# A change to a kernel

A Trainium2 kernel in raw Bass. Each change is traced through the code before it is run; then its result is given, and at the end why.

## The inputs

From the reference program:

~~~python
D_MODEL = 1024
BATCH = 1
SEQ = 512
DEPTH = 1
D_MIX = D_MODEL
GLA_WIDTH = D_MIX // 2
GLA_HEADS = 4
GLA_DV = GLA_WIDTH // GLA_HEADS
GLA_DK = GLA_DV // 2
GLA_KW = GLA_HEADS * GLA_DK
GLA_GATE_RANK = 16
GLA_TAU = 16.0
GLA_CHUNK = 64
ATT_WIDTH = D_MIX - GLA_WIDTH
ATT_HEADS = 8
ATT_HD = ATT_WIDTH // ATT_HEADS
ROT_DIM = ATT_HD // 4
ROPE_THETA = 500000.0
DILATED_PATTERNS = ((128, 1), (512, 4), (2048, 16))
ATT_BLOCK = 128
D_FF = 2816
EPS = 1e-6
IN_SIZES = (GLA_KW, GLA_KW, GLA_WIDTH, GLA_WIDTH, GLA_GATE_RANK, ATT_WIDTH, ATT_WIDTH, ATT_WIDTH)
D_IN = GLA_KW * 2 + GLA_WIDTH * 2 + GLA_GATE_RANK + ATT_WIDTH * 3
kernel_name = "hymba_gla_dilated_macaron_layer"
_drawn_inputs = setup_inputs
def setup_inputs(seed: int = 0) -> dict:
    key = jax.random.key(seed)
    ks = jax.random.split(key, 20)
    f32 = jnp.float32
    def nrm(k, shape, fan_in):
        return jax.random.normal(k, shape, f32) * (fan_in ** -0.5)
    def gain(k, shape):
        return 1.0 + 0.02 * jax.random.normal(k, shape, f32)
    x = jax.random.normal(ks[0], (BATCH, SEQ, D_MODEL), f32)
    positions = jnp.broadcast_to(jnp.arange(SEQ, dtype=jnp.int32)[None, :], (BATCH, SEQ))
    return {
        "x": x,
        "positions": positions,
        "ffn1_norm": gain(ks[1], (DEPTH, D_MODEL)),
        "ffn1_w1": nrm(ks[2], (DEPTH, D_MODEL, D_FF), D_MODEL),
        "ffn1_w3": nrm(ks[3], (DEPTH, D_MODEL, D_FF), D_MODEL),
        "ffn1_w2": nrm(ks[4], (DEPTH, D_FF, D_MODEL), D_FF),
        "mix_norm": gain(ks[5], (DEPTH, D_MODEL)),
        "w_in": nrm(ks[6], (DEPTH, D_MODEL, D_IN), D_MODEL),
        "gla_w_a2": nrm(ks[7], (DEPTH, GLA_GATE_RANK, GLA_KW), GLA_GATE_RANK),
        "gla_b_a": 0.01 * jax.random.normal(ks[8], (DEPTH, GLA_KW), f32),
        "gla_out_norm": gain(ks[9], (DEPTH, GLA_WIDTH)),
        "att_out_norm": gain(ks[10], (DEPTH, ATT_WIDTH)),
        "w_out": nrm(ks[11], (DEPTH, D_MIX, D_MODEL), D_MIX),
        "ffn2_norm": gain(ks[12], (DEPTH, D_MODEL)),
        "ffn2_w1": nrm(ks[13], (DEPTH, D_MODEL, D_FF), D_MODEL),
        "ffn2_w3": nrm(ks[14], (DEPTH, D_MODEL, D_FF), D_MODEL),
        "ffn2_w2": nrm(ks[15], (DEPTH, D_FF, D_MODEL), D_FF),
        "final_norm": gain(ks[16], (D_MODEL,)),
    }
def setup_inputs(seed=0):
    import zlib
    import numpy as np
    out = dict(_drawn_inputs(seed))
    spreads = {}
    factors = {'ffn1_norm': 4.655,
     'gla_b_a': 25.91,
     'gla_out_norm': 156.916,
     'att_out_norm': 87.273,
     'ffn2_norm': 25.359,
     'final_norm': 23.348}
    for name, (base, spread) in spreads.items():
        noise = np.random.default_rng([zlib.crc32(name.encode()), seed]).standard_normal(out[name].shape)
        drawn = base * np.exp(spread * noise) if base else spread * noise
        out[name] = __import__('jax').numpy.asarray(drawn.astype(out[name].dtype))
    for name, factor in factors.items():
        out[name] = (out[name] * factor).astype(out[name].dtype)
    return out
~~~

## The kernel

This version passes the check below. Parts that the changes do not touch are left out, as marked.

~~~python
import math
from contextlib import ExitStack
import numpy as np
import concourse.bass as bass
from concourse import mybir
F32 = mybir.dt.float32
F32R = mybir.dt.float32r
I32 = mybir.dt.int32
U32 = mybir.dt.uint32
ALU = mybir.AluOpType
ACT = mybir.ActivationFunctionType
P = 128
D = 1024
S = 512
KC = D // P
ST = S // P
D_FF = 2816
FT = D_FF // P
PARTS = ((0, 12), (12, 22))
GLA_W, GLA_H, GLA_DV, GLA_DK, GLA_KW, GLA_RANK, CHUNK = 512, 4, 128, 64, 256, 16, 64
ATT_W, ATT_H, HD, ROT = 512, 8, 64, 16
# ... lines 22 to 26 left out
T_GQ, T_GK, T_GR, T_AQ, T_AK, T_GA = 0, 2, 4, 8, 9, 16
UP_W, A_W, V_W = 2 * D, 2 * D, 4 * S
FFN_UNITS = FT + 2 * KC
FFN_TILES = 2 * FT + 2 * KC
MIX_UNITS = 4 + 2 + 2 + 4 + 4
GA_COLS = 32
MIX_TILES = 1 + 16 + 8 + 8
# ... lines 34 to 40 stand in the diff
PAIRS = KC // 2
QUAD = 4 * P
B22_AT, B21_AT, B11_AT, B12_AT = 0, QUAD, 2 * QUAD, 3 * QUAD
UP_AT = {(0, 0): B11_AT, (0, 1): B12_AT, (1, 0): B21_AT, (1, 1): B22_AT}
G_FFN1, G_MIX, G_FFN2, G_FINAL, G_GLA, G_ATT, G_BA = 0, 8, 16, 24, 32, 36, 40
N_GAINS = 42
# ... lines 47 to 53 left out
HALF = S // 2
# ... lines 55 to 59 left out
GLA_BANKS = (0, 1, 4, 5)
ATT_BANKS = (6, 2, 3, 7)
# ... lines 62 to 68 left out
def layer_program(nc, xw_dram, positions, gains_in, up1, down1, w_proj, w_ga, w_v, w_a2, w_o, up2, down2,
                  const_in, masks_in, final_gain, out):
    ctx = ExitStack()
    with ctx:
        def sb(name, shape, dt=F32, scope=ctx):
            return scope.enter_context(nc.sbuf_tensor(name, shape, dt))
        def sem(name):
            return ctx.enter_context(nc.semaphore(name))
        def ffn_hidden(n):
            scope = ExitStack()
            g_hi = sb(f"g_hi{n}", [P, PARTS[0][1], S], F32R, scope)
            g_lo = sb(f"g_lo{n}", [P, PARTS[0][1], S], F32R, scope)
            scope.close()
            return g_hi, g_lo
# ... lines 83 to 89 left out
        v_gla = sb("v_gla", [P, ST, GLA_W], F32, mix_low)
# ... lines 91 to 106 left out
        h_hi, h_lo = h_both[:, 0, :, :], h_both[:, 1, :, :]
        w_hi = [sb(f"w_hi{j}", [P, UP_W], F32R) for j in range(2)]
        w_lo = [sb(f"w_lo{j}", [P, UP_W], F32R) for j in range(2)]
# ... lines 110 to 119 left out
        rstd_tok = sb("rstd_tok", [P, ST])
        nrm = sb("nrm", [P, 3, ST])
# ... lines 122 to 124 left out
        rope_c = sb("rope_c", [P, S])
        rope_s = sb("rope_s", [P, S])
        ones_r = sb("ones_r", [P, P], F32R)
        ang, turn, part = rope_c, snap_gate[0], snap_gate[1]
        ident = const[:, C_ID:C_ID + P]
        ones = const[:, C_ONE:C_ONE + P]
        def ffn_memory(n):
            scope = ExitStack()
            gate = sb(f"gate{n}", [P, S], F32, scope)
            prod = sb(f"prod{n}", [P, S], F32, scope)
            above = ExitStack()
            sums = sb(f"tok_sums{n}", [P, PAIRS, 2, 4, S // 2], F32R, above)
# ... lines 137 to 143 stand in the diff
            return (*hidden_mem[n], gate, prod), token if n == 2 else None
        tok_sums = {}
        ffn_mem = {1: ffn_memory(1)[0]}
        mix = ExitStack()
        gt.append([gt1_0, sb("gt1_1", [P, S], F32, mix)])
# ... lines 149 to 159 left out
        k_tok = sb("k_tok", [P, 2 * ST, P], F32, late)
        k_blocks = sb("k_blocks", [P, 2 * ST, P], F32, late)
# ... lines 162 to 176 left out
        ffn_mem[2], (x_tok, tok_sq, tok_ms, x_blocks) = ffn_memory(2)
        spare_chunk = PARTS[0][1] - 1
        att_sum_halves = h_hi[:, 5, :], h_lo[:, 5, :]
        sum_halves = [(hidden_mem[n][0][:, spare_chunk, :], hidden_mem[n][1][:, spare_chunk, :]) for n in (1, 1, 2)]
        ps = [ctx.enter_context(nc.psum_tensor(f"bank{b}", [P, S], F32)) for b in range(8)]
# ... lines 182 to 184 left out
        warm_zero = sem("warm_zero")
        pos_landed = sem("pos_landed")
        w_in = [sem(f"w_in{j}") for j in range(2)]
        first_round = sem("first_round")
        first_split = sem("first_split")
# ... lines 190 to 204 left out
        w_round = sem("w_round")
        w_split = sem("w_split")
# ... lines 207 to 219 left out
        tile_done = sem("tile_done")
# ... lines 221 to 223 left out
        h_round = sem("h_round")
        h_ready = sem("h_ready")
# ... lines 226 to 285 left out
        gla_spread_done = sem("gla_spread_done")
        og_rows = sem("og_rows")
        gla_half = sem("gla_half")
        unit_done = sem("unit_done")
        gain_landed = sem("gain_landed")
        x_turned = sem("x_turned")
# ... lines 292 to 297 stand in the diff
        tok_root = sem("tok_root")
        tok_rstd = sem("tok_rstd")
        fin_last = sem("fin_last")
        ag_done = sem("ag_done")
        ag_out = sem("ag_out")
        u_done = sem("u_done")
# ... lines 304 to 309 left out
        def first_cols(k):
            return slice(2 * k * P, 2 * (k + 1) * P)
        U_MIX, U_FFN2 = FFN_UNITS, FFN_UNITS + MIX_UNITS
        T_MIX, T_FFN2 = FFN_TILES, FFN_TILES + MIX_TILES
        U_LAST = 2 * FFN_UNITS + MIX_UNITS - KC
        N_UNITS = U_LAST + LAST_UNITS
        T_LAST = 2 * FFN_TILES + MIX_TILES - KC
# ... lines 317 to 321 left out
        def slot_of(u):
            return first_half[u] % 2
# ... lines 324 to 333 left out
        def last_bank(t, half):
            return ps[(4 + 2 * t + half) % 8]
# ... lines 336 to 347 left out
        def head_tiles(p):
            return (o_hi[:, p, :], o_lo[:, p, :]) if p < 2 else (h_hi[:, 4 + p, :], h_lo[:, 4 + p, :])
# ... lines 350 to 355 left out
        def strips(s):
            out, at = [], 0
            for i in ATT_TILES[s % PER_PAIR]:
                out.append((i, slice(at, at + P * (i + 1))))
# ... lines 360 to 462 left out
        def _(act):
# ... lines 464 to 668 left out
            U, T = U_MIX - 1, T_MIX
# ... lines 670 to 742 left out
            def scale_scalar(s):
                act.wait_ge(rden_done, s + 1)
                for e in range(2):
                    if on_scalar(s, e):
                        for i, cols in strips(s):
                            q = stat(s, i, e)
                            strip = probs[s % PROB_BUFS][e][:, cols]
                            ins = nc.scalar.activation(strip, strip, ACT.Copy, scale=rden[:, q:q + 1])
                        ins.then_inc(act_scaled, 1)
# ... lines 752 to 762 left out
            def high_heads(p):
                act.wait_ge(pv_done, PER_PAIR * (p + 1))
                nc.scalar.activation(sq_att[p], ps[6 + p % 2][:], ACT.Square).then_inc(att_squared, 1)
                nc.scalar.activation(head_tiles(p)[0], ps[6 + p % 2][:], ACT.Copy,
                                     scale=gains[:, G_ATT + p, :]).then_inc(att_round, 1)
# ... lines 768 to 796 left out
            nc.scalar.activation(rstd[:], ps[7][:], ACT.Ln, bias=const[:, C_EPS:C_EPS + 1],
                                 scale=1.0 / ATT_W).then_inc(att_ln, 1)
            act.wait_ge(att_ln, 1)
            nc.scalar.activation(rstd[:], rstd[:], ACT.Exp, scale=-0.5).then_inc(att_rstd, 1)
            UO, TO = U + 13, T + 25
# ... lines 802 to 818 left out
            nc.scalar.activation(credit[:], credit[:], ACT.Sqrt)
            for v in range(2, LAST_UNITS):
                for move in MOVES_BEFORE[v]:
                    move_blocks(move)
                act.wait_ge(unit_done, v - 1)
# ... lines 824 to 840 stand in the diff
                cols = slice(q * HALF, q * HALF + HALF)
                nc.scalar.activation(x_tok[:, ST - 1, cols], ffn_mem[2][3][:, cols], ACT.Copy,
                                     scale=nrm[:, 1, ST - 1:ST]).then_inc(fin_last, 1)
            act.wait_ge(fin_last, 2)
            act.dma_start(out[ST - 1][:, HALF:S], x_tok[:, ST - 1, HALF:S]).then_inc(stored, 16)
            act.wait_ge(fin_done, 2 * ST)
            act.dma_start(out[ST - 1][:, S + HALF:D], x_tok[:, ST - 1, S + HALF:D]).then_inc(stored, 16)
        @block.vector
        def _(dve):
            def split(u, i, size):
                dve.wait_ge(w_round, first_half[u] + 1 + 2 * i)
                nc.vector.tensor_tensor(w_lo[slot_of(u)][:, 0:size], raw[u % 2][:, 0:size],
                                        w_hi[slot_of(u)][:, 0:size].bitcast(F32), ALU.subtract).then_inc(w_split, 1)
            def quads(cols):
                return cols.rearrange("p (a f) -> p a f", f=2 * P)
            def add_blocks(u):
# ... lines 857 to 859 left out
                if s:
                    dve.wait_ge(w_split, first_half[sevens[s - 1]] + 2)
                a22, a21 = quads(r[:, B22_AT:B22_AT + QUAD]), quads(r[:, B21_AT:B21_AT + QUAD])
                a11, a12 = quads(r[:, B11_AT:B11_AT + QUAD]), quads(r[:, B12_AT:B12_AT + QUAD])
                nc.vector.tensor_tensor(spare(0, 2), a22, a21, ALU.add).then_inc(w_sums, 1)
                nc.vector.tensor_tensor(spare(4, 6), a11, a21, ALU.add).then_inc(w_sums, 1)
                dve.wait_ge(w_sums, 4 * s + 2)
                nc.vector.tensor_tensor(spare(2, 4), spare(0, 2), a11, ALU.add).then_inc(w_sums, 1)
                dve.wait_ge(w_sums, 4 * s + 3)
                nc.vector.tensor_tensor(spare(6, 8), spare(2, 4), a12, ALU.add).then_inc(w_sums, 1)
            def low_half(m):
# ... lines 871 to 874 left out
                s, hi, lo = sevens.index(u), w_hi[m % 2], w_lo[m % 2]
                if side == 0:
# ... lines 877 to 879 left out
                    dve.wait_ge(w_round, m + 1)
                else:
                    dve.wait_ge(w_round, m + 1)
# ... lines 883 to 885 left out
                nc.vector.tensor_tensor(quads(lo[:, at:at + 2 * QUAD]), spare(4 * side, 4 * side + 4),
                                        quads(hi[:, at:at + 2 * QUAD]).bitcast(F32), ALU.subtract).then_inc(w_split, 1)
# ... lines 888 to 899 left out
            def low_h(count, m, col):
                dve.wait_ge(h_round, count + 1)
                nc.vector.scalar_tensor_tensor(h_lo[:, m, :], x[:, m, 0:S], gains[:, col + m, :],
                                               h_hi[:, m, :].bitcast(F32), ALU.mult, ALU.subtract).then_inc(h_ready, 1)
            def clear_sums():
                nc.vector.memset(sumsq[:], 0.0).then_inc(sq_added, 1)
            def add_square(layer, m):
                dve.wait_ge(sq_done, 8 * (layer - 1) + m + 1)
                dve.wait_ge(sq_added, 9 * (layer - 1) + m + 1)
                nc.vector.tensor_tensor(sumsq[:], sumsq[:], square[:], ALU.add).then_inc(sq_added, 1)
# ... lines 910 to 913 left out
            def root_of_tokens(n, factor):
                dve.wait_ge(rstd_done, n + 1)
                for t in range(ST):
                    tok = slice(t * P, (t + 1) * P)
                    ins = nc.vector.tensor_tensor_reduce(out=sumsq[:, tok], in0=rstd[:, tok], in1=ident, scale=factor,
                                                         scalar=0.0, op0=ALU.mult, op1=ALU.add,
                                                         accum_out=rstd_tok[:, t:t + 1])
                ins.then_inc(tok_diag, 1)
# ... lines 922 to 947 left out
            def ffn(layer, base, tbase, g_hi, g_lo, gate, prod, next_gain):
                gb = FT * (layer // 2)
                for kind, u0, t0, n, a in ffn_phases(base, tbase):
# ... lines 951 to 1029 left out
                    def down(i, j):
                        m = 2 * i + j
                        dve.wait_ge(tile_done, t0 + m + 1)
# ... lines 1033 to 1035 left out
                        nc.vector.scalar_tensor_tensor(x[:, m, 0:S], prod[:], 0.5, x[:, m, 0:S],
                                                       ALU.mult, ALU.add).then_inc(tile_out, 1)
# ... lines 1038 to 1045 left out
                    if kind == "up":
                        if a == 0:
                            if layer:
                                low_squares(NORM[layer])
                                mean_square(NORM[layer], ps[6][:], D, rstd[:])
# ... lines 1051 to 1060 left out
                    for j in range(2):
                        if j and layer == 0 and a:
                            dve.wait_ge(ga_in, 16)
                            nc.vector.tensor_tensor(w_gate[:], raw_ga[:],
                                                    gains[:, G_MIX:G_MIX + KC, :].broadcast_to([P, KC, GA_COLS]),
                                                    ALU.mult).then_inc(ga_scaled, 1)
                            dve.wait_ge(wa2_round, 1)
                            nc.vector.tensor_tensor(wa2_lo[:], wa2[:], wa2_hi[:].bitcast(F32),
# ... lines 1069 to 1075 stand in the diff
                else:
                    dve.wait_ge(w_round, 1)
                nc.vector.tensor_tensor(w_lo[0][:, first_cols(m)], x[:, m, S:S + 2 * P],
                                        w_hi[0][:, first_cols(m)].bitcast(F32),
                                        ALU.subtract).then_inc(first_split if m < KC - 1 else w_split, 1)
                low_h(m, m, G_FFN1)
            split(1, 0, unit_size(1))
            for m in range(1, KC):
# ... lines 1084 to 1086 left out
                nc.vector.tensor_tensor(sumsq[:], sumsq[:], first_squares[m], ALU.add).then_inc(first_sum, 1)
# ... lines 1088 to 1091 left out
            def chain(ins):
                steps[0] += 1
                ins.then_inc(dve_step, 1)
                dve.wait_ge(dve_step, steps[0])
            mean_square(1, ps[6][:], D, rstd[:])
# ... lines 1097 to 1100 left out
            U, T = U_MIX - 1, T_MIX
            def query_tile(w, t):
                dve.wait_ge(tile_done, t + 1)
# ... lines 1104 to 1108 left out
            def project(unit, tile, t):
                for w in range(2):
                    dve.wait_ge(tile_done, t + w + 1)
                    nc.vector.tensor_tensor(projT[:, tile + w, :], ps[2 * ((unit + 1) % 2) + w][:], rstd[:],
                                            ALU.mult).then_inc(tile_out, 1)
            def values_out(values, banks, t0):
                dve.wait_ge(tok_diag, 1)
                for t in range(ST):
                    dve.wait_ge(tile_done, t0 + t + 1)
                    nc.vector.tensor_scalar(values[:, t, :], ps[banks[t]][:], rstd_tok[:, t:t + 1], None,
                                            ALU.mult).then_inc(tile_out, 1)
            def rotate(n):
# ... lines 1121 to 1126 left out
                half = ROT // 2
                shuffled = (square, sumsq)[n % 2]
                nc.vector.stream_shuffle(shuffled[:], projT[:, t, :],
                                         [(c + half) % ROT if c < ROT else c for c in range(32)]).then_inc(rope_shuf, 1)
                dve.wait_ge(rope_shuf, n + 1)
                nc.vector.tensor_tensor(shuffled[:], shuffled[:], rope_s[:], ALU.mult).then_inc(rope_sin, 1)
            def rotated(n):
# ... lines 1134 to 1136 left out
                nc.vector.tensor_tensor(projT[:, t, :], projT[:, t, :], (square, sumsq)[n % 2][:],
                                        ALU.add).then_inc(rope_done, 1)
            def mask_scores(s):
                for e in range(2):
# ... lines 1141 to 1143 left out
                    for i, cols in strips(s):
                        q = stat(s, i, e)
                        ins = nc.vector.tensor_tensor_reduce(
# ... lines 1147 to 1149 left out
                    ins.then_inc(s_masked, 1)
            def split_quarter(u, q):
                cols = slice(q * S, q * S + S)
                if q < 3:
                    dve.wait_ge(quarter_round, q + 1)
                else:
                    dve.wait_ge(w_round, first_half[u] + 1)
                ins = nc.vector.tensor_tensor(w_lo[slot_of(u)][:, cols], raw[u % 2][:, cols],
# ... lines 1158 to 1160 left out
            def scale_probs(s):
# ... lines 1162 to 1166 left out
                for e in range(2):
                    if not on_scalar(s, e):
                        for i, cols in strips(s):
                            q = stat(s, i, e)
                            strip = probs[s % PROB_BUFS][e][:, cols]
                            ins = nc.vector.tensor_scalar(strip, strip, rden[:, q:q + 1], None, ALU.mult)
# ... lines 1173 to 1178 left out
            def add_heads(p):
# ... lines 1180 to 1182 left out
                nc.vector.tensor_tensor(sq_att[0], sq_att[0], sq_att[p], ALU.add).then_inc(att_summed, 1)
# ... lines 1184 to 1187 left out
            def gla_cumsum(p):
                dve.wait_ge(log_done, p + 1)
                chain(nc.vector.scalar_tensor_tensor(gt[0][p][:], gt[0][p][:], 0.0, gt[1][p][:], ALU.min, ALU.subtract))
                nc.vector.tensor_tensor_scan(gt[1][p][:], masks[:, M_SCAN:M_SCAN + S], gt[0][p][:], 0.0,
                                             ALU.mult, ALU.add).then_inc(b_done, 1)
# ... lines 1193 to 1207 left out
            def gla_scores_out(g, bank):
                dve.wait_ge(ag_done, g + 1)
                nc.vector.copy_predicated(att_g[g][:], masks[:, M_TRI:M_TRI + S].bitcast(U32),
                                          ps[bank][:]).then_inc(ag_out, 1)
            def gla_states():
                dve.wait_ge(u_done, 2 * (NCH - 1))
                for c in range(NCH - 1):
                    for p in range(2):
                        u = ps[4 + 2 * p + c % 2][:, (c // 2) * P:(c // 2 + 1) * P]
                        if c == 0:
                            ins = nc.vector.tensor_copy(state[p][:, 1, :], u)
                        else:
                            dve.wait_ge(state_done, 2 * c + p - 1)
                            ins = nc.vector.scalar_tensor_tensor(
                                state[p][:, c + 1, :], state[p][:, c, :],
                                gt[0][p][:, c * CHUNK + CHUNK - 1:c * CHUNK + CHUNK], u, ALU.mult, ALU.add)
                        ins.then_inc(state_done, 1)
# ... lines 1225 to 1246 left out
            def add_tokens(t, half):
                cols = slice(half * S, half * S + S)
                dve.wait_ge(tile_done, T_LAST + 2 * t + half + 1)
                dve.wait_ge(x_moved, 16 * MOVES)
                nc.vector.scalar_tensor_tensor(x_tok[:, t, cols], last_bank(t, half)[:], rstd_tok[:, t:t + 1], x_tok[:, t, cols],
                                               ALU.mult, ALU.add).then_inc(tok_added, 1)
            def first_mean(t):
                dve.wait_ge(tok_squared, 2 * t + 1)
                nc.vector.tensor_scalar(tok_ms[:, t:t + 1], tok_sq[:, 2 * t:2 * t + 1], 1.0 / D, EPS,
# ... lines 1256 to 1267 stand in the diff
                chain(nc.vector.scalar_tensor_tensor(z, y, v, y, ALU.mult, ALU.mult))
                chain(nc.vector.scalar_tensor_tensor(z, z, 1.5, y, ALU.add, ALU.mult))
                nc.vector.scalar_tensor_tensor(y, z, -2.0, v, ALU.mult, ALU.mult).then_inc(tok_rstd, 1)
            def scale_tokens(t, lo, hi):
                cols = slice(lo, hi)
                dve.wait_ge(tok_rstd, t + 1)
                nc.vector.scalar_tensor_tensor(quarters(x_tok[:, t, cols]), quarters(x_tok[:, t, cols]),
                                               nrm[:, 1, t:t + 1], final_gains(lo, hi), ALU.mult, ALU.mult).then_inc(fin_done, 1)
            def token_norm(spare):
                for t in range(2):
                    add_tokens(t, 0)
                    add_tokens(t, 1)
                    first_mean(t)
                dve.wait_ge(gain_landed, 16)
                for t in range(2):
                    token_rstd(t)
                    scale_tokens(t, 0, S)
                    scale_tokens(t, S, D)
                add_tokens(2, 0)
                add_tokens(2, 1)
# ... lines 1288 to 1300 stand in the diff
            dve.wait_ge(masks_landed, 16)
            for g in range(GLA_H):
                nc.vector.memset(att_g[g][:], 0.0).then_inc(dve_step, 1)
            steps[0] += GLA_H
            query_tile(1, T + 2)
            split_next(U + 1, 0)
# ... lines 1307 to 1319 left out
            nc.vector.tensor_tensor(rope_c[:], rope_c[:], rstd[:], ALU.mult).then_inc(rope_scaled, 1)
# ... lines 1321 to 1324 left out
            for p in range(2):
                dve.wait_ge(gla_ready, 3 * p + 1)
                nc.vector.transpose(k_blocks[:, ST * p:ST * (p + 1), :],
# ... lines 1328 to 1338 left out
            for t in range(ST):
                dve.wait_ge(tile_done, T + 13 + t + 1)
                nc.vector.tensor_scalar(x[:, 2 * t:2 * t + 2, S:S + 2 * P],
                                        ps[(2, 3, 0, 1)[t]][:].rearrange("p (a f) -> p a f", a=2),
                                        rstd_tok[:, t:t + 1], None, ALU.mult).then_inc(tile_out, 1)
# ... lines 1344 to 1394 left out
            UO, TO = U + 13, T + 25
# ... lines 1396 to 1434 left out
        def _(pe):
# ... lines 1436 to 1439 left out
            def tile_of(slot, w, bank, order=range(KC), wait=None, base=0, hidden_g=None, col_of=proj_col):
                m_hi, m_lo = hidden_g or (h_hi, h_lo)
                for pos, k in enumerate(order):
                    if wait is not None:
                        pe.wait_ge(wait, base + pos + 1)
                    col = col_of(w, k) if hidden_g is None else k * P
                    last = product(ps[bank][:], w_hi[slot][:, col:col + P], w_lo[slot][:, col:col + P],
                                   m_hi[:, k, :], m_lo[:, k, :], pos == 0, pos == len(order) - 1)
                last.then_inc(tile_done, 1)
            def channel_sums(n, bank):
# ... lines 1450 to 1452 left out
                nc.tensor.matmul(ps[bank][:], ones_r[:], high, start=True, stop=False)
                nc.tensor.matmul(ps[bank][:], ones_r[:], low, start=False, stop=True).then_inc(sums_done, 1)
            def ffn(layer, base, tbase, g_hi, g_lo, gate, prod):
                gb, sums = FT * (layer // 2), tok_sums[1 + layer // 2]
                for kind, u0, t0, n, a in ffn_phases(base, tbase):
                    if in_tokens(layer, kind, a):
                        continue
                    def eight(f):
                        first = layer and a == 0 and f == 0
                        pe.wait_ge(w_split, split_count(u0 + f))
                        for w in range(2):
# ... lines 1464 to 1466 left out
                            tile_of(slot_of(u0 + f), w, 2 * (f % 2) + w, wait=h_ready if first and w == 0 else None,
# ... lines 1468 to 1472 left out
                    def seven(f):
                        s, t, m = sevens.index(u0 + f), t0 + 2 * f, first_half[u0 + f]
                        gates, ups = ps[2 * (f % 2)], ps[2 * (f % 2) + 1]
                        left, right = slice(0, HALF), slice(HALF, S)
                        def term(out, side, at, tokens, start=False):
                            hi, lo = w_hi[(m + side) % 2], w_lo[(m + side) % 2]
                            for p in range(PAIRS):
                                cols, both = slice(at + p * P, at + p * P + P), tokens(p)
                                nc.tensor.matmul(out, hi[:, cols], both[:, 0, :], start=start and p == 0, stop=False,
                                                 skip_group_check=True)
                                nc.tensor.matmul(out, hi[:, cols], both[:, 1, :], start=False, stop=False,
                                                 skip_group_check=True)
                                last = nc.tensor.matmul(out, lo[:, cols], both[:, 0, :], start=False, stop=p == PAIRS - 1,
                                                        skip_group_check=True)
                            return last
                        def block(odd, half):
                            return lambda p: h_both[:, :, 2 * p + odd, half]
# ... lines 1490 to 1495 left out
                        pe.wait_ge(w_split, m + 1)
# ... lines 1497 to 1501 left out
                        pe.wait_ge(w_split, m + 2)
                        pe.wait_ge(snap_taken, 4 * s + 3)
                        term(ups[:, left], 1, QUAD, summed(2)).then_inc(term_done, 1)
                        term(gates[:, right], 1, 2 * QUAD, block(1, right)).then_inc(tile_done, 1)
                        pe.wait_ge(snap_taken, 4 * s + 4)
                        term(ups[:, left], 1, 0, summed(3)).then_inc(tile_done, 1)
                    def first_unit():
                        def weights_ready(k, own, whole):
                            if k < KC - 1:
# ... lines 1511 to 1536 stand in the diff
                            col = up_col(w, k)
                            nc.tensor.matmul(ps[bank][:], w_hi[slot][:, col:col + P], h_hi[:, k, :],
                                             start=k == 0, stop=False)
                            nc.tensor.matmul(ps[bank][:], w_hi[slot][:, col:col + P], h_lo[:, k, :],
                                             start=False, stop=False)
                        split()
                        for k in range(KC):
                            col = up_col(w, k)
                            last = nc.tensor.matmul(ps[bank][:], w_lo[slot][:, col:col + P], h_hi[:, k, :],
                                                    start=False, stop=k == KC - 1)
                        last.then_inc(tile_done, 1)
                    def second_unit():
                        late_low(1, 0, 2, lambda: pe.wait_ge(w_round, 2), lambda: pe.wait_ge(w_split, 2))
                        for k in range(KC):
                            col = up_col(1, k)
                            last = product(ps[3][:], w_hi[1][:, col:col + P], w_lo[1][:, col:col + P],
                                           h_hi[:, k, :], h_lo[:, k, :], k == 0, k == KC - 1)
                            if k == KC // 2 - 1:
                                channel_sums(0, 6)
                        last.then_inc(tile_done, 1)
                    def down(i, j, first=False):
                        t = t0 + 2 * i + j
                        pe.wait_ge(w_split, first_half[u0 + j] + 1 + 2 * i)
                        pe.wait_ge(tile_out, t + BANK_CREDIT - 1)
                        tile_of(slot_of(u0 + j), 0, 4 + j, order=range(parts[a]), wait=g_ready if first else None,
                                base=gb + a, hidden_g=(g_hi, g_lo))
# ... lines 1563 to 1569 left out
                    down(0, 0, first=True)
                    down(0, 1)
                    with pe.Fori(1, n // 2) as i:
                        for j in range(2):
                            down(i, j)
# ... lines 1575 to 1581 stand in the diff
            tile_of(slot_of(U_MIX), 0, 0, wait=h_ready, base=8)
            pe.wait_ge(ga_scaled, 1)
            for k in range(KC):
                g = k % 4
                last = nc.tensor.matmul(ps[4][GA_COLS * g:GA_COLS * (g + 1), :], w_gate[:, k, :], x[:, k, 0:S],
                                        start=k < 4, stop=k >= 4)
            last.then_inc(tile_done, 1)
            pe.wait_ge(sq_added, 9)
            channel_sums(1, 6)
            U, T = U_MIX - 1, T_MIX
            tile_of(slot_of(U_MIX), 1, 1)
            def project(unit, t, n_before):
                pe.wait_ge(w_split, split_count(U + unit))
                pe.wait_ge(tile_out, BANK_CREDIT + n_before + 1)
                for w in range(2):
                    tile_of(slot_of(U + unit), w, 2 * ((unit + 1) % 2) + w)
            def project_values(unit, half, banks, free):
                slot = slot_of(U + unit)
                pe.wait_ge(w_split, split_count(U + unit))
                for t in range(ST):
                    if half == 0:
                        free(t)
                    tok = slice(t * P, (t + 1) * P)
                    for k in range(4):
                        c = 4 * half + k
                        cols = slice(k * S, (k + 1) * S)
                        last = product(ps[banks[t]][:], h_hi[:, c, tok], h_lo[:, c, tok],
                                       w_hi[slot][:, cols], w_lo[slot][:, cols], c == 0, c == KC - 1)
                    if half:
                        last.then_inc(tile_done, 1)
                if half == 0:
                    last.then_inc(v_half, 1)
            def gla_scores(p, banks):
                for c in range(NCH):
                    tok = slice(c * CHUNK, (c + 1) * CHUNK)
                    out = slice(CHUNK * (c % 2), CHUNK * (c % 2) + CHUNK)
                    for e in range(2):
                        r = GLA_DK * e
                        last = nc.tensor.matmul(ps[banks[e]][out, tok], projT[r:r + GLA_DK, T_GK + p, tok],
                                                projT[r:r + GLA_DK, T_GQ + p, tok], start=True, stop=True)
                        if c == NCH - 1:
                            last.then_inc(ag_done, 1)
            def gla_adds():
                pe.wait_ge(tile_out, BANK_CREDIT + T + 13)
                pe.wait_ge(k_moved, 16 * MOVES)
                for c in range(NCH - 1):
                    rows = slice(CHUNK * (c % 2), CHUNK * (c % 2) + CHUNK)
                    for p in range(2):
                        for hh in range(2):
                            g = 2 * p + hh
                            last = nc.tensor.matmul(
                                ps[4 + 2 * p + c % 2][hh * GLA_DK:(hh + 1) * GLA_DK, (c // 2) * P:(c // 2 + 1) * P],
                                k_tok[rows, ST * p + c // 2, hh * GLA_DK:(hh + 1) * GLA_DK],
                                v_gla[rows, c // 2, g * P:(g + 1) * P], start=True, stop=True)
                        last.then_inc(u_done, 1)
            def gla_within(p, turn):
                for t in range(ST):
                    for e in ((1, 0) if turn else (0, 1)):
                        g, rows = 2 * p + (e ^ turn), slice(CHUNK * e, CHUNK * e + CHUNK)
                        tok = slice(t * P + CHUNK * e, t * P + CHUNK * e + CHUNK)
                        for side in range(2):
                            dv = slice(side * CHUNK, side * CHUNK + CHUNK)
                            last = nc.tensor.matmul(ps[4 + g][dv, tok], v_gla[rows, t, g * P + side * CHUNK:
                                                                              g * P + side * CHUNK + CHUNK],
                                                    att_g[g][rows, tok], start=t == 0 and turn == 0, stop=turn == 1,
                                                    skip_group_check=True)
                        if turn and t == ST - 1:
                            last.then_inc(og_done, 1)
            def gla_across(p):
                for c in range(1, NCH):
                    tok = slice(c * CHUNK, (c + 1) * CHUNK)
                    for e in range(2):
                        r = GLA_DK * e
                        for side in range(2):
                            dv = slice(side * CHUNK, side * CHUNK + CHUNK)
                            last = nc.tensor.matmul(ps[4 + 2 * p + e][dv, tok], state[p][r:r + GLA_DK, c, dv],
                                                    projT[r:r + GLA_DK, T_GQ + p, tok],
                                                    start=False, stop=False, skip_group_check=True)
                        if c == NCH - 1:
                            last.then_inc(og_rows, 1)
# ... lines 1662 to 1760 left out
            def weigh_values(s):
# ... lines 1762 to 1769 left out
                for i, cols in strips(s):
                    for j in range(i + 1):
                        for e in range(2):
                            h, at = 2 * p + e, cols.start + j * P
                            last = nc.tensor.matmul(ps[6 + p % 2][HD * e:HD * (e + 1), i * P:(i + 1) * P],
                                                    att_values(j, h), probsT[s % 2][e][:, at:at + P],
                                                    start=j == 0, stop=j == i, skip_group_check=True)
                last.then_inc(pv_done, 1)
            UO, TO = U + 13, T + 25
            def chunk(m, k, bank, hi, lo, first, last):
                w, slot = m % 2, slot_of(UO + m // 2)
                col = (w * KC + k) * P
                return product(ps[bank][:], w_hi[slot][:, col:col + P], w_lo[slot][:, col:col + P], hi, lo, first, last)
            def gla_part(m, half):
                if half == 0:
                    pe.wait_ge(w_split, split_count(UO + m // 2))
# ... lines 1786 to 1791 left out
                for k in (2 * half, 2 * half + 1):
                    if m == 0:
                        pe.wait_ge(cat_ready, k + 1)
                    ins = chunk(m, k, GLA_BANKS[m % 4], cat_hi[:, k, :], cat_lo[:, k, :], k == 0, k == 3)
                if half:
                    ins.then_inc(gla_part_done, 1)
            def heads_part(m, pairs):
                if m >= 4 and pairs[0] == 0:
                    pe.wait_ge(att_part, m - 3)
                for p in pairs:
# ... lines 1802 to 1804 left out
                    ins = chunk(m, 4 + p, ATT_BANKS[m % 4], hi, lo, p == 0, p == 3)
                    if m == KC - 1 and p == 2:
                        ins.then_inc(h_free, 1)
                if pairs[-1] == 3:
                    ins.then_inc(tile_done, 1)
# ... lines 1810 to 1836 left out
            for m in range(4, KC):
                gla_part(m, 0)
                gla_part(m, 1)
                heads_part(m, range(4))
            ffn(2, U_FFN2, T_FFN2, *ffn_mem[2])
            g_hi, g_lo = ffn_mem[2][0:2]
# ... lines 1843 to 1849 stand in the diff
                    pe.wait_ge(w_split, split_count(U_LAST + k // 2))
                pe.wait_ge(g_ready, FT + PARTS[1][0] + k + 1)
                for t in range(ST):
                    if k == 0 and t >= 2:
                        pe.wait_ge(tile_out, BANK_CREDIT + T_LAST - 2 * (3 - t))
                    for half in range(2):
                        ins = last_product(t, half, k)
                if k % 2:
                    ins.then_inc(unit_done, 1)
            pe.wait_ge(w_split, split_count(U_LAST + LAST_UNITS - 2))
            pe.wait_ge(g_ready, 2 * FT)
            for t in range(2):
                for half in range(2):
                    for k in (LAST_KC - 4, LAST_KC - 3):
# ... lines 1864 to 1873 stand in the diff
    c[:, C_ID:C_ID + P] = np.eye(P)
    c[:, C_ONE:C_ONE + P] = 1.0
    dist = (S - P + row)[:, None] - np.arange(S)[None, :]
    seen = sum(((dist >= 0) & (dist % d == 0) & (dist // d <= w // d)).astype(np.float64) for w, d in PATTERNS)
    masks = np.zeros((P, N_MASKS), np.float32)
    masks[:, M_STRIP:M_STRIP + S] = np.where(seen > 0, np.log(np.maximum(seen, 1)) / SCORE_SCALE, FAR)
    tri = (row[:, None] // CHUNK == row[None, :] // CHUNK) & (row[:, None] <= row[None, :])
    masks[:, M_TRI:M_TRI + S] = np.tile(tri, (1, ST))
# ... lines 1882 to 1891 left out
def kernel(x, positions, ffn1_norm, ffn1_w1, ffn1_w3, ffn1_w2, mix_norm, w_in, gla_w_a2, gla_b_a, gla_out_norm,
# ... lines 1893 to 1895 left out
    def col(v):
# ... lines 1897 to 1913 left out
    d2b = np.asarray(ffn2_w2)[0][PARTS[1][0] * P:].reshape(LAST_UNITS, 2, P, D).transpose(0, 2, 1, 3)
    d2b = d2b.reshape(LAST_UNITS, P, 2 * D)
    arrays = {
        "xw": np.concatenate([np.asarray(x)[0].T.reshape(KC, P, S), first], axis=2),
        "positions": np.asarray(positions).reshape(1, S),
        "gains": np.concatenate([col(v) for v in (ffn1_norm, mix_norm, ffn2_norm, final_norm, gla_out_norm,
# ... lines 1920 to 1930 left out
        "final_gain": np.asarray(final_norm).reshape(1, D),
# ... lines 1932 to 1935 left out
    out = nc.dram_tensor("out", (ST, P, D), F32, kind="ExternalOutput").ap()
# ... lines 1937 to 1941 left out
~~~

## The check

Each version is built for the chip and then run in the instruction-level simulator with its race detector on. The run must end, and the outputs must be finite and agree with the reference within bounds. A version can fail by a data race, a semaphore race, a deadlock, NaN or inf, wrong values, a read of memory that it has not written, or a refusal by the build. The simulator fills memory that was never written with NaN and refuses most reads of bytes that still belong to an earlier tile. The race detector takes semaphore waits and drains, with what follows from them, as order. Queue order serves between TensorE's matmuls and transposes, except in the row-tile case below; on another engine it does not order a compute instruction's write after an earlier compute instruction's read, whatever the distance. It also counts as data races, when nothing orders them, two engines on one PSUM bank and 32-partition quadrant, reads included; two matmuls from different row tiles of one tiling mode into one bank and quadrant; and two Pool instructions in which different Q7 cores both read or both write the same 16 partitions, the cores being counted from each operand's start partition. A wait on an engine's compute instruction covers its earlier compute instructions. Most reads of SBUF or PSUM bytes last written under another tensor's name are refused, padding included.

## Change 1, to the kernel above

~~~diff
--- before.py
+++ after.py
@@ -34,7 +34,7 @@
 BANK_CREDIT = 4
 LAST_KC = PARTS[1][1] - PARTS[1][0]
 LAST_UNITS, STAIR = LAST_KC // 2, 4
-WARM = 3
+WARM = 9
 SEVEN = {(0, 0): (5, 6, 7, 8, 9, 10, 11), (0, 12): tuple(range(10)), (2, 0): tuple(range(4, 12)),
          (2, 12): tuple(range(10))}
 TOKEN_SUMS = {0: {1: (1,), 2: (2, 3)}, 2: {0: (1,), 1: (2, 3)}}
@@ -137,7 +137,7 @@
             above.close()
             if n == 2:
                 token = (sb("x_tok", [P, ST, D], F32, scope),
-                         sb("tok_sq", [P, 2 * ST], F32, scope), sb("tok_ms", [P, ST], F32, scope),
+                         sb("tok_sq", [P, 2 * ST + 1], F32, scope), sb("tok_ms", [P, ST], F32, scope),
                          sb("x_blocks", [P, ST, D], F32, scope))
             scope.close()
             tok_sums[n] = sums
@@ -292,6 +292,7 @@
         x_moved = sem("x_moved")
         tok_added = sem("tok_added")
         tok_weighed = sem("tok_weighed")
+        quarter_done = sem("quarter_done")
         tok_squared = sem("tok_squared")
         tok_bias = sem("tok_bias")
         tok_double = sem("tok_double")
@@ -824,17 +825,28 @@
                 split(U_LAST + v, 0, UP_W)
             junk = (square, sumsq)
             for t in range(ST):
-                for half in range(2):
+                for half in range(1 if t == ST - 1 else 2):
                     n = 2 * t + half
                     act.wait_ge(tok_added, n + 1)
                     if n >= 2:
                         act.wait_ge(tok_squared, n - 1)
                     nc.scalar.activation(junk[half][:], x_tok[:, t, half * S:half * S + S], ACT.Square,
                                          accum_out=tok_sq[:, n:n + 1]).then_inc(tok_squared, 1)
-                act.wait_ge(tok_squared, 2 * t + 2)
-                act.wait_ge(tok_bias, t + 1)
-                nc.scalar.activation(nrm[:, 1, t:t + 1], tok_sq[:, 2 * t + 1:2 * t + 2], ACT.Sqrt,
-                                     bias=tok_ms[:, t:t + 1], scale=1.0 / D).then_inc(tok_root, 1)
+                if t < ST - 1:
+                    act.wait_ge(tok_squared, 2 * t + 2)
+                    act.wait_ge(tok_bias, t + 1)
+                    nc.scalar.activation(nrm[:, 1, t:t + 1], tok_sq[:, 2 * t + 1:2 * t + 2], ACT.Sqrt,
+                                         bias=tok_ms[:, t:t + 1], scale=1.0 / D).then_inc(tok_root, 1)
+            for q in range(2):
+                act.wait_ge(tok_added, 2 * ST + q)
+                act.wait_ge(tok_squared, 2 * ST - 2)
+                nc.scalar.activation(junk[1][:, q * HALF:(q + 1) * HALF],
+                                     x_tok[:, ST - 1, S + q * HALF:S + (q + 1) * HALF], ACT.Square,
+                                     accum_out=tok_sq[:, 2 * ST - 1 + q:2 * ST + q]).then_inc(tok_squared, 1)
+            act.wait_ge(tok_squared, 2 * ST + 1)
+            act.wait_ge(tok_bias, ST + 1)
+            nc.scalar.activation(nrm[:, 1, ST - 1:ST], tok_sq[:, 2 * ST:2 * ST + 1], ACT.Sqrt,
+                                 bias=tok_ms[:, ST - 1:ST], scale=1.0 / D).then_inc(tok_root, 1)
             act.wait_ge(tok_rstd, ST)
             act.wait_ge(tok_weighed, 1)
             for q in range(2):
@@ -1069,7 +1081,7 @@
                                                     ALU.subtract).then_inc(wa2_split, 1)
                         down(n // 2 - 1, j)
             nc.vector.memset(credit[:], 0.0).then_inc(tile_out, BANK_CREDIT)
-            nc.vector.memset(rope_c[:], 0.0).then_inc(warm_zero, 1)
+            nc.vector.memset(rope_c[:, 0:P], 0.0).then_inc(warm_zero, 1)
             for m in range(KC):
                 if m < KC - 1:
                     dve.wait_ge(first_round, m + 1)
@@ -1256,12 +1268,28 @@
                                         ALU.mult, ALU.add).then_inc(tok_bias, 1)
                 nc.vector.tensor_scalar(nrm[:, 0, t:t + 1], tok_sq[:, 2 * t:2 * t + 1], -2.0 / D, -2.0 * EPS,
                                         ALU.mult, ALU.add).then_inc(tok_double, 1)
+            def add_quarter(q):
+                out = x_tok[:, ST - 1, S + q * HALF:D]
+                if q:
+                    dve.wait_ge(tile_done, T_LAST + 2 * ST)
+                    dve.wait_ge(tok_added, 2 * ST)
+                else:
+                    dve.wait_ge(quarter_done, 1)
+                nc.vector.scalar_tensor_tensor(out, last_bank(0 if q else ST - 1, 1)[:, q * HALF:S],
+                                               rstd_tok[:, ST - 1:ST], out, ALU.mult, ALU.add).then_inc(tok_added, 1)
+            def third_mean():
+                v, ms, part = nrm[:, 0, ST - 1:ST], tok_ms[:, ST - 1:ST], tok_sq[:, 2 * ST - 1:2 * ST]
+                dve.wait_ge(tok_squared, 2 * ST)
+                dve.wait_ge(tok_bias, ST)
+                nc.vector.scalar_tensor_tensor(ms, part, 1.0 / D, ms, ALU.mult, ALU.add).then_inc(tok_bias, 1)
+                dve.wait_ge(tok_double, ST)
+                nc.vector.scalar_tensor_tensor(v, part, -2.0 / D, v, ALU.mult, ALU.add).then_inc(tok_double, 1)
             def token_rstd(t):
-                one = slice(t, t + 1)
+                one, end = slice(t, t + 1), t == ST - 1
                 v, y, z = nrm[:, 0, one], nrm[:, 1, one], nrm[:, 2, one]
-                dve.wait_ge(tok_squared, 2 * t + 2)
-                dve.wait_ge(tok_double, t + 1)
-                chain(nc.vector.scalar_tensor_tensor(v, tok_sq[:, 2 * t + 1:2 * t + 2], -2.0 / D, v,
+                dve.wait_ge(tok_squared, 2 * t + 2 + end)
+                dve.wait_ge(tok_double, t + 1 + end)
+                chain(nc.vector.scalar_tensor_tensor(v, tok_sq[:, 2 * t + 1 + end:2 * t + 2 + end], -2.0 / D, v,
                                                      ALU.mult, ALU.add))
                 chain(nc.vector.reciprocal(v, v))
                 dve.wait_ge(tok_root, t + 1)
@@ -1288,13 +1316,15 @@
                 first_mean(2)
                 token_rstd(2)
                 scale_tokens(2, 0, S)
+                scale_tokens(2, S, D)
                 add_tokens(3, 0)
+                add_quarter(0)
+                first_mean(3)
+                add_quarter(1)
+                third_mean()
                 dve.wait_ge(tok_added, 2 * ST - 1)
                 nc.vector.tensor_tensor(quarters(spare[:]), quarters(x_tok[:, ST - 1, 0:S]), final_gains(0, S),
                                         ALU.mult).then_inc(tok_weighed, 1)
-                first_mean(3)
-                add_tokens(3, 1)
-                scale_tokens(2, S, D)
                 token_rstd(3)
                 scale_tokens(3, S, S + HALF)
                 scale_tokens(3, S + HALF, D)
@@ -1511,26 +1541,23 @@
                                 pe.wait_ge(own, k + 1)
                             else:
                                 pe.wait_ge(whole, 1)
-                        for pos in range(KC + 1):
-                            if pos < KC:
-                                weights_ready(pos, first_round, w_round)
-                                pe.wait_ge(h_round, pos + 1)
-                                for w in range(2):
-                                    col = (2 * pos + w) * P
-                                    nc.tensor.matmul(ps[4 + w][:], w_hi[0][:, col:col + P], h_hi[:, pos, :],
-                                                     start=pos == 0, stop=False)
-                            if pos:
-                                k = pos - 1
-                                weights_ready(k, first_split, w_split)
-                                pe.wait_ge(h_ready, k + 1)
-                                for w in range(2):
-                                    col = (2 * k + w) * P
-                                    nc.tensor.matmul(ps[4 + w][:], w_hi[0][:, col:col + P], h_lo[:, k, :],
-                                                     start=False, stop=False)
-                                    last = nc.tensor.matmul(ps[4 + w][:], w_lo[0][:, col:col + P], h_hi[:, k, :],
-                                                            start=False, stop=k == KC - 1)
-                                    if k == KC - 1:
-                                        last.then_inc(tile_done, 1)
+                        for k in range(KC):
+                            weights_ready(k, first_round, w_round)
+                            pe.wait_ge(h_round, k + 1)
+                            for w in range(2):
+                                col = (2 * k + w) * P
+                                nc.tensor.matmul(ps[4 + w][:], w_hi[0][:, col:col + P], h_hi[:, k, :],
+                                                 start=k == 0, stop=False)
+                            weights_ready(k, first_split, w_split)
+                            pe.wait_ge(h_ready, k + 1)
+                            for w in range(2):
+                                col = (2 * k + w) * P
+                                nc.tensor.matmul(ps[4 + w][:], w_hi[0][:, col:col + P], h_lo[:, k, :],
+                                                 start=False, stop=False)
+                                last = nc.tensor.matmul(ps[4 + w][:], w_lo[0][:, col:col + P], h_hi[:, k, :],
+                                                        start=False, stop=k == KC - 1)
+                                if k == KC - 1:
+                                    last.then_inc(tile_done, 1)
                     def late_low(slot, w, bank, rounded, split):
                         rounded()
                         for k in range(KC):
@@ -1575,7 +1602,7 @@
             parts = {a: b - a for a, b in PARTS}
             pe.wait_ge(warm_zero, 1)
             for _ in range(WARM):
-                nc.tensor.matmul(ps[7][:], rope_c[:, 0:P], rope_c[:], start=True, stop=True)
+                nc.tensor.matmul(ps[7][:, 0:P], rope_c[:, 0:P], rope_c[:, 0:P], start=True, stop=True)
             ffn(0, 0, 0, *ffn_mem[1])
             pe.wait_ge(w_split, split_count(U_MIX))
             pe.wait_ge(tile_out, BANK_CREDIT + T_MIX - 1)
@@ -1843,7 +1870,8 @@
             def last_product(t, half, k):
                 tok, slot, col = slice(t * P, (t + 1) * P), slot_of(U_LAST + k // 2), k % 2 * D + half * S
                 return product(last_bank(t, half)[:], g_hi[:, k, tok], g_lo[:, k, tok], w_hi[slot][:, col:col + S],
-                               w_lo[slot][:, col:col + S], k == 0, k == LAST_KC - 1)
+                               w_lo[slot][:, col:col + S], k == 0,
+                               k == LAST_KC - (STAIR + 1 if t == ST - 1 and half else 1))
             pe.wait_ge(tile_out, BANK_CREDIT + T_LAST - 2 * LAST_KC)
             for k in range(LAST_KC - STAIR):
                 if k % 2 == 0:
@@ -1864,10 +1892,24 @@
                         last_product(t, half, k)
             pe.wait_ge(w_split, split_count(U_LAST + LAST_UNITS - 1))
             for t in range(ST):
-                for half in range(2):
+                for half in range(1 if t == ST - 1 else 2):
                     for k in range(LAST_KC - (2 if t < 2 else 4), LAST_KC):
                         ins = last_product(t, half, k)
                     ins.then_inc(tile_done, 1)
+            for q in range(2):
+                if q:
+                    pe.wait_ge(tok_added, 2)
+                for k in range(LAST_KC - 4, LAST_KC):
+                    tok, slot = slice((ST - 1) * P, ST * P), slot_of(U_LAST + k // 2)
+                    cols = slice(k % 2 * D + S + q * HALF, k % 2 * D + S + (q + 1) * HALF)
+                    out = last_bank(0 if q else ST - 1, 1)[:, q * HALF:(q + 1) * HALF]
+                    nc.tensor.matmul(out, g_hi[:, k, tok], w_hi[slot][:, cols], start=q == 1 and k == LAST_KC - 4, stop=False,
+                                     skip_group_check=True)
+                    nc.tensor.matmul(out, g_hi[:, k, tok], w_lo[slot][:, cols], start=False, stop=False,
+                                     skip_group_check=True)
+                    ins = nc.tensor.matmul(out, g_lo[:, k, tok], w_hi[slot][:, cols], start=False,
+                                           stop=k == LAST_KC - 1, skip_group_check=True)
+                ins.then_inc(tile_done if q else quarter_done, 1)
 def _constants():
     c = np.zeros((P, N_CONST), np.float32)
     row = np.arange(P)
~~~

### Trace

1. The hunks, in order.
- `WARM` goes from 3 to 9.
- `tok_sq` gets nine columns in place of eight.
- A semaphore `quarter_done` is added.
- ScalarE tail: token tile 3 squares its first half as before (n = 6). Its second half is squared in two 256-column quarters into `tok_sq` columns 7 and 8, with a separate Sqrt.
- VectorE: the warm memset covers `rope_c[:, 0:P]` only.
- VectorE: `add_quarter` and `third_mean` are new; `token_rstd` takes `end`.
- VectorE `token_norm`: the order of calls changes.
- TensorE `first_unit`: the skewed loop becomes a straight one over banks 4 and 5.
- TensorE warm matmuls shrink to 128 columns of bank 7.
- `last_product` has a new stop flag for tile 3, half 1.
- TensorE tail: tile 3, half 1 becomes two quarters, in bank 3 and in bank 5.

2. Warm-up. The memset writes `rope_c[:, 0:P]`, and the matmul reads exactly `rope_c[:, 0:P]` as both operands after `pe.wait_ge(warm_zero, 1)`. Nothing unwritten is read there. Could a later reader need the zeros in columns 128 to 511? `ang` is `rope_c`, and the lines that fill it from the positions are left out. The name serves there as the angle buffer to be filled; the printed lines show no reader of zeros. The output `ps[7][:, 0:P]` is start and stop each time, and the printed later users, such as `last_product`, open with `start=True`.

3. `tok_sq` growth. It was 32 bytes and is 36 per partition, so `x_blocks` moves by a few bytes. The scope already reaches past `sums`: `sums` is 4·2·4·256·4 = 32768 bytes, while `x_tok` plus `x_blocks` are already 32768, and the small tensors come on top. Growth is small, and the fp32 starts stay multiples of four. The total cannot be formed from the printed lines.

4. `first_unit`. Old waits: `first_round`/`w_round`, `h_round` pos+1, then `first_split`/`w_split`, `h_ready` k+1. All four remain, now for one k in turn.
- k = 0: `first_round` 1, `h_round` 1, start on banks 4 and 5; then `first_split` 1, `h_ready` 1.
- k = 3: values of 4.
- k = 7: `w_round` 1, `h_round` 8, `w_split` 1, `h_ready` 8, stop, two `tile_done`.

Can PE waiting earlier for the split of k block its producer? VectorE's loop step m waits on `first_round`/`w_round` and `h_round` and posts `first_split` and `h_ready`; no PE increment is among its printed waits. The new order only loses overlap.

5. Bank map of the tail. `last_bank(t, half)` is `ps[(4 + 2t + half) % 8]`: tile 0 in 4, 5; tile 1 in 6, 7; tile 2 in 0, 1; tile 3 in 2, 3. `LAST_KC` is 10 and `STAIR` 4, so the first loop covers k = 0..5. For tile 3 half 1, stop falls on k = 10 - 5 = 5, the last one there.

6. Quarter 0 on PE: k = 6..9 into bank 3, columns 0:256, `start=False`. Is adding after a stop legal? By the Trainium skill's PSUM page, `last_mm` has no observable effect, so with the bits still set the matmuls add. `skip_group_check=True` is given, and `seven` already uses this form of stop followed by more terms. The three products, g_hi·w_hi, g_hi·w_lo and g_lo·w_hi, complete the pair. k//2 is 3 and 4, both of whose splits are awaited earlier. Only `w_hi`/`w_lo` slots of units 3 and 4 are read, and no later unit overwrites them, since `LAST_UNITS` is 5.

7. Quarter 1 on PE: k = 6..9 into bank 5, columns 256:512, start only at k = 6. Is bank 5 free? Its reader is `add_tokens(0, 1)`, the second `tok_added`, and `pe.wait_ge(tok_added, 2)` stands before. The first matmul clears the whole bank's bits, but columns 0:256 of bank 5 are finished with.

8. VectorE sums. `add_quarter(0)`: `out` is columns S:D, with bank 3's 0:512. Columns 0:256 hold ten k, columns 256:512 hold six. `add_quarter(1)`: S+256:D plus bank 5's 256:512, the other four k. The sum is whole. Operand widths are 512 and 256. Each instruction has one PSUM tensor. `quarter_done` 1 follows bank 3's last matmul, so no PE write meets the read. Quarter 1 waits `tile_done` T_LAST+8: tiles 0..2 give 6, tile 3 half 0 gives 7, q = 1 gives 8. Its read of `out` after the previous write is closed by `tok_added` 8. The dropped `x_moved` wait was already met in `add_tokens(3, 0)` on this engine.

9. `tok_added` runs 1..6 for tiles 0..2, 7 for (3,0), 8 and 9 for the quarters. ScalarE n = 6 waits 7; q waits 8 then 9. While ScalarE squares S:S+256, VectorE writes only S+256:D; these are disjoint bytes.

10. ScalarE junk buffer: both quarters write `junk[1]`, last written by n = 5, the sixth `tok_squared`; `wait_ge(tok_squared, 6)` orders that, and the quarters use disjoint halves. Accumulators go to columns 7:8 and 8:9, inside nine.

11. Statistics of tile 3. `first_mean(3)` waits `tok_squared` 7 and reads column 6, posting `tok_bias` 4 and `tok_double` 4. `third_mean` waits 8, 4, then `tok_double` 4, and posts 5 and 5. Sqrt waits `tok_squared` 9 and `tok_bias` 5: c8/D + (c6/D + EPS + c7/D). `token_rstd(3)` waits 9 and 5 and reads column 8:9. For t = 2, `end` is False, giving 6, 3 and column 5 as before. All three parts enter both forms once.

12. Could the new order deadlock? VectorE: `token_rstd(2)` needs `tok_root` 3, which ScalarE posts in its t = 2 trip needing from VectorE only `tok_added` 6 and `tok_bias` 3. Then 7, quarter 0 (PE needs nothing from VectorE for it), `first_mean(3)` needs `tok_squared` 7, quarter 1 needs `tok_added` 2, `third_mean` needs 8, `token_rstd(3)` needs 9 and `tok_root` 4, posted after `tok_bias` 5. Every wait has its producer ahead of it.

13. Late writes. `fin_done` is still posted 5, 6 for tile 2 and 7, 8 for tile 3. `scale_tokens(3, …)` overwrites squared data after `tok_squared` 9, and reads after `tok_rstd`. ScalarE's write of `x_tok[:, 3, 0:S]` follows `tok_rstd` 4 and `tok_weighed` 1, which cover the square of n = 6 and the VectorE read. The move of `tok_weighed` later only delays it. Each of `tok_added`, `tok_squared`, `tok_bias`, `tok_double` and `quarter_done` is incremented by one engine, so no two posters compete on them.

14. Forecast: no fault was found. The riskiest new access is PE's reuse of bank 5 for the last quarter; `pe.wait_ge(tok_added, 2)` closes it against `add_tokens(0, 1)`, and `tile_done` T_LAST+8 closes it against the read. What remains uncertain is the unseen filling of `rope_c` and the SBUF layout. A pass is expected.

Verdict before the run: it passes the check (chance of passing: 90 in 100).

### Result

The version passed the check. It also gave the right result on a Trainium2 chip.

## Why change 1 passed

A near version failed with a data race:

~~~text
PsumBankConflict: PSUM bank conflict (core 0): DVE READ(bank3) and the earlier PE WRITE(bank3) both use PSUM bank 3, partitions 0-31, and nothing orders them: the earlier instruction is PE instruction #5647 and engine DVE is only synchronized with PE instructions through #5635.
Prior Instruction I-10213 :  PE Matmult out=[dt.float32@bank3_set+256:[[512, 128], [1, 256]]] in=[dt.float32r@w_hi1_set+1792:[[2048, 128], [1, 256]], dt.float32r@g_lo2_set+4992:[[6144, 128], [1, 128]]] start_tensor_calc=False stop_tensor_calc=True tile_size=(128, 128) tile_position=(0, 0)  update:S[tile_done]++1
[cut]
~~~

From that version to this one (the hunks that bear on the fault; one other is left out):

~~~diff
--- before.py
+++ after.py
@@ -1270,12 +1270,12 @@
                                         ALU.mult, ALU.add).then_inc(tok_double, 1)
             def add_quarter(q):
-                cols, bank = slice(S + q * HALF, S + (q + 1) * HALF), last_bank(ST - 1, 1)
+                out = x_tok[:, ST - 1, S + q * HALF:D]
                 if q:
                     dve.wait_ge(tile_done, T_LAST + 2 * ST)
+                    dve.wait_ge(tok_added, 2 * ST)
                 else:
                     dve.wait_ge(quarter_done, 1)
-                nc.vector.scalar_tensor_tensor(x_tok[:, ST - 1, cols], bank[:, q * HALF:(q + 1) * HALF],
-                                               rstd_tok[:, ST - 1:ST], x_tok[:, ST - 1, cols],
-                                               ALU.mult, ALU.add).then_inc(tok_added, 1)
+                nc.vector.scalar_tensor_tensor(out, last_bank(0 if q else ST - 1, 1)[:, q * HALF:S],
+                                               rstd_tok[:, ST - 1:ST], out, ALU.mult, ALU.add).then_inc(tok_added, 1)
             def third_mean():
                 v, ms, part = nrm[:, 0, ST - 1:ST], tok_ms[:, ST - 1:ST], tok_sq[:, 2 * ST - 1:2 * ST]
@@ -1897,9 +1898,11 @@
                     ins.then_inc(tile_done, 1)
             for q in range(2):
+                if q:
+                    pe.wait_ge(tok_added, 2)
                 for k in range(LAST_KC - 4, LAST_KC):
                     tok, slot = slice((ST - 1) * P, ST * P), slot_of(U_LAST + k // 2)
                     cols = slice(k % 2 * D + S + q * HALF, k % 2 * D + S + (q + 1) * HALF)
-                    out = last_bank(ST - 1, 1)[:, q * HALF:(q + 1) * HALF]
-                    nc.tensor.matmul(out, g_hi[:, k, tok], w_hi[slot][:, cols], start=False, stop=False,
+                    out = last_bank(0 if q else ST - 1, 1)[:, q * HALF:(q + 1) * HALF]
+                    nc.tensor.matmul(out, g_hi[:, k, tok], w_hi[slot][:, cols], start=q == 1 and k == LAST_KC - 4, stop=False,
                                      skip_group_check=True)
                     nc.tensor.matmul(out, g_hi[:, k, tok], w_lo[slot][:, cols], start=False, stop=False,
~~~

The riskiest place is the tail, where TensorE writes the second quarter while VectorE adds the first. `add_quarter(0)` waits only `quarter_done` 1, posted by the last matmul of quarter 0, so the twelve matmuls of quarter 1 (four k, three products) may still run during its read.

The near version put both quarters in bank 3. Its message shows exactly this pair: VectorE reads bank 3, and PE #5647 writes `bank3_set+256` and updates `tile_done`, while VectorE is ordered only through #5635, twelve instructions earlier. The columns are disjoint, but that does not help. The message counts by bank and partitions, and the Trainium skill's PSUM page says two engines on one bank and quadrant collide even at disjoint columns.

Here `last_bank(0 if q else ST - 1, 1)` sends quarter 1 to bank 5, so bank 3 gets no write after `quarter_done`. Bank 5 was last read by `add_tokens(0, 1)`, the second `tok_added`, and `pe.wait_ge(tok_added, 2)` stands before the reuse.

The sum stays whole. Bank 3 holds ten k in columns 0:256 and six in 256:512; bank 5 adds the other four, with `start` at its first matmul. `dve.wait_ge(tok_added, 2 * ST)` orders the second add after the first write of the shared columns.

The trace in hindsight. The forecast was right. Steps 7 and 8 decided it: bank 5 is free after `tok_added` 2, and `quarter_done` 1 follows the last write to bank 3, so no TensorE write meets either read. The counts recompute: `T_LAST` plus 8, `tok_added` 8 and 9, `tok_squared` 9, `tok_bias` 5, twelve matmuls per quarter.



Step 2 rested on left-out lines for the filling of `rope_c`, and step 3 on an SBUF total that cannot be formed. The passing run settles both doubts for this build, and the right result on the chip agrees.

To carry over. When one PSUM output is split so that VectorE reads the first part while TensorE still accumulates the second, check that the parts lie in different banks or quadrants; disjoint columns do not suffice. Then check that the bank taken for the second part has a wait on its last reader.
